# A change to a kernel

A Trainium2 kernel in Tile. Each change is traced through the code before it is run; then its result is given, and at the end why.

## The inputs

From the reference program:

~~~python
D_MODEL = 2048
BATCH = 1
SEQ = 1024
DEPTH = 1
D_MIX = D_MODEL
POOL_WIDTH = D_MIX // 2
N_POOL_GROUPS = 4
POOL_GROUP_WIDTH = POOL_WIDTH // N_POOL_GROUPS
POOL_WINDOWS = (2, 4, 8, 16)
ATTN_WIDTH = D_MIX - POOL_WIDTH
HEAD_DIM = 128
N_HEADS = ATTN_WIDTH // HEAD_DIM
N_KV_HEADS = 2
HEAD_GROUP = N_HEADS // N_KV_HEADS
IDX_HEADS = 16
IDX_DIM = 64
TOPK_MAX = 256
ATTN_BLOCK = 128
N_BUCKETS = 32
MAX_DISTANCE = 128
N_GROUPS = 4
EXPERTS_PER_GROUP = 8
N_EXPERTS = N_GROUPS * EXPERTS_PER_GROUP
TOPK_EXPERTS = 2
D_EXPERT = D_MODEL // 4
MOE_BLOCK = 128
EPS = 1e-6
NEG_INF = -1e30
P_IN = (POOL_WIDTH + N_HEADS * HEAD_DIM + 2 * N_KV_HEADS * HEAD_DIM
        + IDX_HEADS * IDX_DIM + IDX_DIM + IDX_HEADS)
kernel_name = "hybrid_pool_dsa_hmoe_block"
_drawn_inputs = setup_inputs
def setup_inputs(seed: int = 0) -> dict:
    key = jax.random.key(seed)
    ks = jax.random.split(key, 20)
    f32 = jnp.float32
    nrm = lambda k, shape, sc: jax.random.normal(k, shape, f32) * sc
    return {
        "x": nrm(ks[0], (BATCH, SEQ, D_MODEL), 1.0),
        "c": nrm(ks[1], (BATCH, D_MODEL), 1.0),
        "w_ada": nrm(ks[2], (DEPTH, D_MODEL, 6 * D_MODEL), 0.5 * D_MODEL ** -0.5),
        "b_ada": nrm(ks[3], (DEPTH, 6 * D_MODEL), 0.02),
        "g_mix": 1.0 + nrm(ks[4], (DEPTH, D_MODEL), 0.05),
        "w_in": nrm(ks[5], (DEPTH, D_MODEL, P_IN), D_MODEL ** -0.5),
        "w_pool": nrm(ks[6], (DEPTH, N_POOL_GROUPS, POOL_GROUP_WIDTH, POOL_GROUP_WIDTH), POOL_GROUP_WIDTH ** -0.5),
        "pool_scale": 1.0 + nrm(ks[7], (DEPTH, POOL_WIDTH), 0.1),
        "rel_bias": nrm(ks[8], (N_BUCKETS, N_HEADS), 0.5),
        "w_out": nrm(ks[9], (DEPTH, D_MIX, D_MODEL), D_MIX ** -0.5),
        "g_ffn": 1.0 + nrm(ks[10], (DEPTH, D_MODEL), 0.05),
        "w_group": nrm(ks[11], (DEPTH, D_MODEL, N_GROUPS), D_MODEL ** -0.5),
        "b_group": nrm(ks[12], (DEPTH, N_GROUPS), 0.01),
        "w_router": nrm(ks[13], (DEPTH, D_MODEL, N_EXPERTS), D_MODEL ** -0.5),
        "b_router": nrm(ks[14], (DEPTH, N_EXPERTS), 0.01),
        "w_gate": nrm(ks[15], (DEPTH, N_EXPERTS, D_MODEL, D_EXPERT), D_MODEL ** -0.5),
        "w_up": nrm(ks[16], (DEPTH, N_EXPERTS, D_MODEL, D_EXPERT), D_MODEL ** -0.5),
        "w_down": nrm(ks[17], (DEPTH, N_EXPERTS, D_EXPERT, D_MODEL), D_EXPERT ** -0.5),
        "g_final": 1.0 + nrm(ks[18], (D_MODEL,), 0.05),
    }
def setup_inputs(seed=0):
    import zlib
    import numpy as np
    out = dict(_drawn_inputs(seed))
    spreads = {}
    factors = {'g_mix': 3.957, 'rel_bias': 4.409, 'g_ffn': 3.101, 'b_group': 8.0, 'b_router': 8.0}
    for name, (base, spread) in spreads.items():
        noise = np.random.default_rng([zlib.crc32(name.encode()), seed]).standard_normal(out[name].shape)
        drawn = base * np.exp(spread * noise) if base else spread * noise
        out[name] = __import__('jax').numpy.asarray(drawn.astype(out[name].dtype))
    for name, factor in factors.items():
        out[name] = (out[name] * factor).astype(out[name].dtype)
    return out
~~~

## The kernel

This version passes the check below. Parts that the changes do not touch are left out, as marked.

~~~python
import math
from collections import deque
from contextlib import ExitStack
import concourse.bass as bass
import concourse.tile as tile
from concourse import mybir
from concourse._compat import with_exitstack
F32 = mybir.dt.float32
F32R = mybir.dt.float32r
BF16 = mybir.dt.bfloat16
I32 = mybir.dt.int32
AF = mybir.ActivationFunctionType
OP = mybir.AluOpType
AX = mybir.AxisListType
PSUM = bass.MemoryType.PSUM
DRAM = bass.MemoryType.DRAM
P = 128
D = 2048
KT = D // P
S = 1024
HT = 512
NB = S // P
# ... lines 23 to 27 left out
CAP, CAP2, NBIG = 112, 64, 16
NE = 32
# ... lines 30 to 36 left out
def t5_steps():
    out, nxt = [], 1
    for rel in range(16, 129):
        b = int(math.log(rel / 16) / math.log(8) * 16 + 1e-9)
        while nxt <= b and nxt <= 15:
# ... lines 42 to 44 left out
class Later:
# ... lines 46 to 50 left out
    def pump(self, amount):
        self.credit += amount
        while self.q and self.credit > 0:
            c, fn = self.q.popleft()
# ... lines 55 to 58 left out
    def drain(self):
        while self.q:
            self.q.popleft()[1]()
@with_exitstack
def hybrid_block(ctx, tc, x, c, w_ada, b_ada, g_mix, w_in, w_pool, pool_scale, rel_bias, w_out,
# ... lines 64 to 71 left out
    def scratch(name, shape, dt=F32):
        return dram.tile(shape, dt, name=name)
    qT_d = [scratch(f"qT_d{i}", [1024, S]) for i in range(2)]
    yT_d = scratch("yT_d", [1024, S])
    oT_d = scratch("oT_d", [1024, S])
    kT_d = [scratch(f"kT_d{i}", [256, S]) for i in range(2)]
    v_d = [scratch(f"v_d{i}", [S, 256]) for i in range(2)]
# ... lines 79 to 85 stand in the diff
    last = tc.keep_in_program_order
    def mm_ps():
        return psum.tile([P, 512], F32, name="mm", bufs=4)
    def tr_ps():
        return psum.tile([P, 512], F32, name="tr", bufs=4)
    def split(hi, lo, src, pin=None):
        for i in (nc.scalar.copy(hi, src), nc.vector.tensor_sub(lo, src, hi.bitcast(F32))):
            if pin:
                pin(i)
    def mm3(o, a, b, first, final, pin=None):
        i = nc.tensor.matmul(o, a[0], b[0], start=first, stop=False)
        if pin:
            pin(i)
        nc.tensor.matmul(o, a[0], b[1], start=False, stop=False)
        nc.tensor.matmul(o, a[1], b[0], start=False, stop=final)
    ident = cst.tile([P, P], F32, name="ident")
    before = cst.tile([P, P], BF16, name="before")
# ... lines 103 to 106 left out
    pid = cst.tile([P, 1], F32, name="pid")
    nc.gpsimd.iota(pid, pattern=[[0, 1]], base=0, channel_multiplier=1,
                   allow_small_or_imprecise_dtypes=True)
    def rstd(r, ss):
        n = r.shape[-1]
        nc.vector.tensor_scalar(r, ss, 1.0 / D, EPS, op0=OP.mult, op1=OP.add)
# ... lines 113 to 117 left out
        nc.vector.tensor_scalar(z, z, -0.5, 1.5, op0=OP.mult, op1=OP.add)
# ... lines 119 to 131 left out
    with ExitStack() as es:
# ... lines 133 to 135 left out
        for hf in (1, 0):
# ... lines 137 to 142 left out
        wst = es.enter_context(tc.tile_pool(name="wst", bufs=2))
# ... lines 144 to 146 left out
        nc.gpsimd.iota(jp, pattern=[[1, P]], base=0, channel_multiplier=-1)
        nc.vector.tensor_scalar(ident, jp, 0.0, None, op0=OP.is_equal)
        nc.vector.tensor_scalar(before, jp, 0.0, None, op0=OP.is_gt)
        def evt():
            return ev.tile([P, 528], F32, name="ev")
        def load_w(col0, k0, nk, w):
            wt = max(w, P)
            raw = wst.tile([P, nk, wt], F32, name="wraw")
# ... lines 155 to 175 left out
        def tick(rate, at, of, fill, cols=1):
# ... lines 177 to 180 left out
        def col(col0, rate, fill=(), bank=mm_ps, by_half=False, ps=None, width=P, pin=None, t0=0):
            ps = ps or [bank(), bank()]
            fill = list(fill)
# ... lines 184 to 198 left out
        def key(g, fill=()):
# ... lines 200 to 212 left out
        def pool_mix(pl, g, wp, ps, bank):
            w = WIN[g]
            wph, wpl = wp
            us, zs = {}, [None, None]
# ... lines 217 to 223 left out
            def mix(hf, i):
# ... lines 225 to 247 left out
                if hf == 0:
                    cn = sm.tile([P, 16], F32, name="cn")
                    nc.gpsimd.iota(cn, pattern=[[1, 16]], base=1, channel_multiplier=0,
                                   allow_small_or_imprecise_dtypes=True)
# ... lines 252 to 257 left out
        def pair(g, bank, rate=0, fill=(), before=None):
            fill = list(fill)
# ... lines 260 to 277 left out
        def pool_fill(g, wp, ps, pl, bank, at=(1, 8, 11, 14, 22, 26)):
# ... lines 279 to 293 left out
        for t in range(NB):
# ... lines 295 to 306 left out
            for k2 in range(KT // 2):
                pt = tr_ps()
# ... lines 309 to 326 left out
        for hf in range(2):
# ... lines 328 to 338 left out
        def scaled(k_):
# ... lines 340 to 342 left out
            pa = tr_ps()
# ... lines 344 to 424 left out
        ps = pair(3, mm_ps, before=ahead)
# ... lines 426 to 428 left out
        ps = pair(2, tr_ps, fill=f)
# ... lines 430 to 432 left out
        ps = col(C_KI, RATE, f, width=80)
# ... lines 434 to 547 left out
        with e1:
            ix = e1.enter_context(tc.tile_pool(name="ix", bufs=1, reuse_waits="tile"))
# ... lines 550 to 575 left out
            def score(m, ps):
                held = {}
                def stack(a, hf):
                    r0 = a * 64
# ... lines 580 to 607 left out
            for m in range(8):
                fill = score(m, nxt)
# ... lines 610 to 615 left out
            for b in range(NB):
                dg = sc[b][:, b * P:(b + 1) * P]
                nc.gpsimd.affine_select(dg, dg, pattern=[[-1, P]], compare_op=OP.is_ge, fill=NEG,
                                        base=0, channel_multiplier=1)
            topk(range(2, NB), (6, 7))
        with ExitStack() as e1:
# ... lines 622 to 634 left out
            def bucket():
# ... lines 636 to 640 left out
                nc.gpsimd.iota(rl, pattern=[[-1, 384]], base=255, channel_multiplier=0,
                               allow_small_or_imprecise_dtypes=True)
# ... lines 643 to 654 left out
            def value(hf):
# ... lines 656 to 663 left out
                for t in range(0, 4, 2):
# ... lines 665 to 668 left out
                    r0 = hf * HT + t * P
# ... lines 670 to 696 left out
    def pool_of(es, name):
        return es.enter_context(tc.tile_pool(name=name, bufs=1, reuse_waits="tile"))
    wp0 = [pool_of(wo1, f"wo0_{i}") for i in range(4)]
    wp1 = wo1.enter_context(tc.tile_pool(name="wo1", bufs=1, reuse_waits="tile"))
    def out_chunk(k0, n4, pool):
        raw = wp1.tile([P, 2, 512], F32, name="oraw", bufs=2)
# ... lines 703 to 715 left out
    with ExitStack() as es:
        kv = es.enter_context(tc.tile_pool(name="kv", bufs=1, reuse_waits="tile"))
        lg = es.enter_context(tc.tile_pool(name="lg", bufs=1, reuse_waits="tile"))
# ... lines 719 to 737 left out
        def probs(b, g):
# ... lines 739 to 742 left out
            for hh in range(4):
# ... lines 744 to 748 left out
                st = lg.tile([P, 3], F32, name="st", bufs=4)
# ... lines 750 to 771 left out
        def weigh(b, g, pr):
            po = tr_ps()
            for s_ in range(b + 1):
                pt = tr_ps()
# ... lines 776 to 787 left out
        def row_load(i):
            r, ns = i // 4, slice(i % 4 * 512, (i % 4 + 1) * 512)
            a = at.tile([P, 512], F32, name="ra", bufs=2)
            nc.sync.dma_start(a, acc_d[r * P:(r + 1) * P, ns])
            accs[i] = a
        def row_sum(i):
            r, n0 = i // 4, i % 4 * 512
            ro = at.tile([P, 512], F32, name="ro")
            nc.sync.dma_start(ro[0:1, :], b_ada[(r + 2) * D + n0:(r + 2) * D + n0 + 512].rearrange("(o n) -> o n", o=1))
            pa = tr_ps()
            last(nc.tensor.matmul(pa[:32, :], ones, accs.pop(i), start=True, stop=True))
            nc.vector.tensor_add(ro[0:1, :], ro[0:1, :], pa[0:1, :])
# ... lines 800 to 803 left out
        for i, (b, g) in enumerate(order):
# ... lines 805 to 824 left out
    def row_bc(t, src):
        last(nc.sync.dma_start(t, bass.AP(tensor=src.tensor, offset=src.offset, ap=[[0, P], [1, src.shape[-1]]])))
    rt = ctx.enter_context(tc.tile_pool(name="rt", bufs=1, side="right", reuse_waits="tile"))
    oh = rt.tile([P, 2, NB, NE], F32, name="oh")
    gt = rt.tile([P, 2, NB], F32, name="gt")
    rk = rt.tile([P, 2, NB], F32, name="rk")
    cnt = rt.tile([P, NE], F32, name="cnt")
# ... lines 832 to 837 stand in the diff
        wp3 = [pool_of(es, f"wo3_{i}") for i in range(4)]
        wo = es.enter_context(tc.tile_pool(name="wo", bufs=1, reuse_waits="tile"))
        gt1 = wo.tile([P, D], F32, name="gt1")
        a2 = wo.tile([P, D], F32, name="a2")
        sh2 = wo.tile([P, D], F32, name="sh2")
        wr = wo.tile([P, KT, 36], F32, name="wr")
        br = wo.tile([P, 36], F32, name="br")
# ... lines 845 to 851 stand in the diff
            return wo.tile([P, 512], F32, name="we", bufs=3)
        def small(name, *shape):
            return wo.tile([P, *shape], F32, name=name, bufs={"ssq": 2, "lg": 2, "m": 4}.get(name, 1))
        def bc(ap, *shape):
            return ap.to_broadcast([P, *shape])
        def mixed(a):
            return a.rearrange("t (p k) -> t k p", k=4)
        def tiled(a):
            return a.rearrange("t (k p) -> t k p", k=4)
        def mod_rows():
            r1, r2, g2 = [wo.tile([P, D], F32, name="g", bufs=4) for _ in range(3)]
            row_bc(r1, row_d[1])
            row_bc(r2, row_d[2])
            row_bc(g2, g_ffn)
            for c0 in range(0, D, 512):
                cs_ = slice(c0, c0 + 512)
# ... lines 868 to 873 stand in the diff
                nc.tensor.transpose(pt[:, j * P:(j + 1) * P], src[:, j * P:(j + 1) * P], ident)
            hT = wo.tile([P, 4, P], F32, name="h2T", bufs=2)
            nc.scalar.copy(hT, pt.rearrange("p (a b) -> p a b", b=P))
            return hT
        def logits(po, hT, n4):
            for j in range(4):
                nc.tensor.matmul(po, hT[:, j, :], wr[:, n4 * 4 + j, :], start=(j == 0), stop=(j == 3))
        def rows_of(t, src):
            last(nc.sync.dma_start(t, src.rearrange("(k p) -> k p", p=P)))
        def const_logits():
            po = tr_ps()
            for n4 in range(4):
                logits(po[:, n4 * 36:(n4 + 1) * 36], columns(sh2[:, n4 * 512:(n4 + 1) * 512]), n4)
            for n4 in range(4):
                nc.vector.tensor_add(br, br, po[:, n4 * 36:(n4 + 1) * 36])
        def first_max(dst, val, n):
            m, tmp, m2 = small("m", 4), small(f"tmp{n}", 4, n), small("m2", 4)
            nc.vector.tensor_reduce(m, val, axis=AX.X, op=OP.max)
            nc.vector.tensor_tensor(tmp, val, bc(m[:, :, None], 4, n), op=OP.is_equal)
            nc.vector.tensor_tensor(tmp, tmp, bc(nm[:, None, NE - n:], 4, n), op=OP.mult)
# ... lines 894 to 907 stand in the diff
            g4, e32 = lg[:, :, :4], lg[:, :, 4:].rearrange("p t (g e) -> p t g e", g=NG)
            o4 = small("o4", 4, 4)
            mg = first_max(o4, g4, 4)
            ex, sx = small("ex", 4, 4), small("sx", 4)
            nc.vector.tensor_tensor(ex, g4, bc(mg[:, :, None], 4, 4), op=OP.subtract)
            nc.scalar.activation(ex, ex, AF.Exp)
            nc.vector.tensor_scalar(o4, o4, 1.0, -NEG, op0=OP.subtract, op1=OP.mult)
            em = small("em", 4, NE)
            for t in range(4):
                nc.vector.tensor_tensor(em[:, t, :].rearrange("p (g e) -> p g e", g=NG), e32[:, t],
                                        bc(o4[:, t, :, None], NG, 8), op=OP.add)
            m1 = first_max(oh[:, 0, ht, :], em, NE)
            nc.vector.tensor_reduce(sx, ex, axis=AX.X, op=OP.add)
            nc.vector.scalar_tensor_tensor(em, oh[:, 0, ht, :], GONE, em, op0=OP.mult, op1=OP.add)
            m2 = first_max(oh[:, 1, ht, :], em, NE)
# ... lines 923 to 925 left out
            nc.vector.scalar_tensor_tensor(g0, d2, 1.0, sx, op0=OP.add, op1=OP.mult)
            nc.vector.reciprocal(gt[:, 0, ht], g0)
            nc.vector.tensor_mul(gt[:, 1, ht], gt[:, 0, ht], d2)
        def tables(hf):
            ht = slice(hf * 4, hf * 4 + 4)
            ab = abs_[hf]
            nc.vector.tensor_add(ab, oh[:, 0, ht, :], oh[:, 1, ht, :])
            pp = tr_ps()
            for t in range(4):
                seen = [abs_[i // 4][:, i % 4, :] for i in range(hf * 4 + t)]
                for i, v in enumerate(seen):
# ... lines 937 to 943 stand in the diff
                nc.vector.tensor_tensor(scr, pp[:, :P].rearrange("p (t e) -> p t e", e=NE), oh[:, j, ht, :], op=OP.mult)
                nc.vector.tensor_reduce(rk[:, j, ht], scr, axis=AX.X, op=OP.add)
                nc.vector.tensor_tensor(sel[:, j], bc(slot[:, None, :], 4, P), bc(rk[:, j, ht, None], 4, P),
                                        op=OP.is_equal)
# ... lines 948 to 967 stand in the diff
                q = nc.tensor.matmul(pc[:, :NE], onesb, abs_[i // 4][:, i % 4, :], start=(i == 0), stop=(i == NB - 1))
                if i == 0:
                    last(q)
            nc.vector.tensor_copy(cnt, pc[:, :NE])
        def accum(mix, ps, n4, k_from, k_to, mid=None):
            late = 4 if k_to == KT else 0
            for k0 in range(k_from, k_to - late, 2):
# ... lines 975 to 977 left out
                for t in range(4):
                    tt = slice(t * P, (t + 1) * P)
# ... lines 980 to 982 left out
            if late:
                cks = [out_chunk(KT - 4, n4, wp2), out_chunk(KT - 2, n4, wp1)]
                for t in range(4):
                    tt = slice(t * P, (t + 1) * P)
# ... lines 987 to 990 left out
        def load_x(hf, st, n4):
            ns = slice(n4 * 512, (n4 + 1) * 512)
            for t in range(4):
                xc = st["x"][n4, t] = wo.tile([P, 512], F32, name="xc", bufs=8)
                r0 = (hf * 4 + t) * P
                last(nc.sync.dma_start(xc, x[r0:r0 + P, ns]))
        def residual(hf, st, ps, n4):
            ns = slice(n4 * 512, (n4 + 1) * 512)
            for t in range(4):
                fast = nc.vector if hf and n4 == 3 else nc.gpsimd
                r0 = (hf * 4 + t) * P
                e = wot()
                nc.vector.tensor_mul(e, ps[t], gt1[:, ns])
                x1 = st["x"].pop((n4, t))
                fast.tensor_add(x1, x1, e)
                e2_ = wot()
                nc.scalar.activation(e2_, x1, AF.Square, accum_out=st["ssq"][:, t, n4:n4 + 1])
# ... lines 1008 to 1013 stand in the diff
            for t in range(4):
                logits(po[:, t * 36:(t + 1) * 36], columns(st["g"][t][:, n4 * 512:(n4 + 1) * 512]), n4)
            pv = po[:, :144].rearrange("p (t n) -> p t n", n=36)
            if n4 == 0:
                nc.vector.tensor_copy(st["lg"], pv)
            else:
# ... lines 1020 to 1032 stand in the diff
            mix = [load_mix(hf, k, (wp0 + wp3)[k // 2]) for k in range(KT)]
            st = {"x": {}, "g": [None] * 4, "ssq": small("ssq", 4, 4), "lg": small("lg", 4, 36)}
            banks = [[(tr_ps if n4 % 2 else mm_ps)() for _ in range(4)] for n4 in range(2 if hf == 0 else 0)]
            for n4 in range(len(banks)):
                accum(mix, banks[n4], n4, 0, 8)
            for n4 in range(4):
                if n4 < len(banks):
                    ps = banks[n4]
                    accum(mix, ps, n4, 8, KT)
                else:
                    ps = [mm_ps() for _ in range(4)]
                    accum(mix, ps, n4, 0, KT, (lambda: score(st, n4 - 1)) if hf and n4 else None)
                load_x(hf, st, n4)
                if hf == 0 and n4 == 0:
                    row_bc(gt1, row_d[0])
                    mod_rows()
                    for c4 in range(4):
                        for w, cs_ in ((w_group, slice(0, 4)), (w_router, slice(4, 36))):
                            last(nc.sync.dma_start(wr[:, c4 * 4:c4 * 4 + 4, cs_], w[c4 * 512:(c4 + 1) * 512, :]
# ... lines 1052 to 1056 left out
                if n4 >= 2 or hf:
# ... lines 1058 to 1060 left out
                    if hf == 0 and n4 == 2:
                        const_logits()
                        score(st, 0)
                    if n4 and not hf:
                        score(st, n4 - 1)
                residual(hf, st, ps, n4)
            if hf == 0:
                def pend(st=st):
                    score(st, 3)
                    finish(0, st)
            else:
                score(st, 3)
                finish(1, st)
    wo1.close()
    def gather(A, idx, rows=CAP, fill=False):
# ... lines 1076 to 1107 stand in the diff
            yield xT
    def weight_chunks(wg, wu, wd):
        for w in (wg, wu):
            for k0 in range(0, KT, 4):
                yield w[k0 * P:(k0 + 4) * P, :].rearrange("(p k) n -> p k n", k=4)
        for k in range(4):
            yield wd[k * P:(k + 1) * P, :].rearrange("p (a n) -> p a n", n=512)
    def load(A, src):
        raw = A.raw()
# ... lines 1117 to 1122 stand in the diff
            split(hi, lo, raw[:, i:i + 2, :], pin)
            out += [(hi[:, j, :], lo[:, j, :]) for j in range(2)]
            pin = None
        return out
    def hidden(A, chunks, xh, xl, nxt=None):
        pgu = []
        for _ in range(2):
            ps, k = mm_ps(), 0
            for k0 in range(0, KT, 4):
                for w in halves(A, chunks()):
                    mm3(ps, (xh[:, k, :], xl[:, k, :]), w, k == 0, k == KT - 1)
                    k += 1
            pgu.append(ps)
        wd0 = halves(A, chunks())
# ... lines 1137 to 1140 left out
        res = list(nxt())[-1] if nxt else None
        pt = tr_ps()
        for k in range(4):
            nc.tensor.transpose(pt[:, k * P:(k + 1) * P], sg[:, k * P:(k + 1) * P], ident)
        ah, al = A.ah(), A.al()
        split(ah, al, pt.rearrange("p (a b) -> p a b", b=P))
        return ah, al, wd0, res
    def gated(y, py, gate, gt2, n4):
        ns = slice(n4 * 512, (n4 + 1) * 512)
        nc.vector.scalar_tensor_tensor(y[:, ns], py, gate, gt2[:, ns], op0=OP.mult, op1=OP.mult)
    def expert(A, chunks, gt2, cols, gate, nxt=None):
        ah, al, w, res = hidden(A, chunks, *cols, nxt)
        py = [mm_ps() for _ in range(4)]
        for k in range(4):
            if k:
                w = halves(A, chunks(), last if k == 1 else None)
# ... lines 1157 to 1162 left out
    def few(A, chunks, gt2, xT, gate, nxt):
        pf = tr_ps()
        sums = [A.sg(), A.us()]
        sig, aT = A.sig(), A.aT()
        def fold(i):
            for f in range(4):
                nc.tensor.matmul(pf[:, (i * 4 + f) * CAP2:(i * 4 + f + 1) * CAP2], sums[i][:, f * P:(f + 1) * P], folds,
                                 start=True, stop=True)
        for i in range(2):
            ps, k = mm_ps(), 0
            for k0 in range(0, KT, 4):
                raw = chunks()
                for j in range(4):
                    h = k % 2 * CAP2
                    nc.tensor.matmul(ps[h:h + CAP2, :], xT[:, k, :], raw[:, j, :], start=(k < 2), stop=(k >= KT - 2))
                    k += 1
                if i == 1 and k0 == 4:
                    fold(0)
                    nc.scalar.activation(sig, pf[:, :4 * CAP2], AF.Sigmoid)
                    nc.vector.tensor_mul(sig, sig, pf[:, :4 * CAP2])
            nc.scalar.copy(sums[i][:, :256], ps[:, :256])
# ... lines 1184 to 1188 left out
        nc.vector.tensor_mul(aT.rearrange("p a b -> p (a b)"), sig, pf[:, 4 * CAP2:])
        for res in steps:
            pass
        py = [mm_ps() for _ in range(2)]
        for k in range(4):
            raw = chunks()
            for n4 in range(4):
                h = n4 % 2 * CAP2
                nc.tensor.matmul(py[n4 // 2][h:h + CAP2, :], aT[:, k, :], raw[:, n4, :], start=(k == 0), stop=(k == 3))
        y = A.y()
        for n4 in range(4):
            h, ns = slice(n4 % 2 * CAP2, n4 % 2 * CAP2 + CAP2), slice(n4 * 512, (n4 + 1) * 512)
            nc.vector.scalar_tensor_tensor(y[:CAP2, ns], py[n4 // 2][h, :], gate[h], gt2[h, ns], op0=OP.mult, op1=OP.mult)
        return y, res
    def scatter(y, idx, rows=CAP):
        nc.gpsimd.indirect_dma_start(out=ya_d, out_offset=bass.IndirectOffsetOnAxis(ap=idx[:rows], axis=0),
                                     in_=y[:rows], in_offset=None, compute_op=OP.add,
                                     bounds_check=S - 1, oob_is_err=False)
    class Tiles:
        def __init__(self, x, raws, bufs):
            self.x, self.raws, self.bufs, self.n, self.h = x, raws, bufs, 0, 0
            self.m = self.halves = None
        def xg(self):
# ... lines 1212 to 1217 stand in the diff
            return self.x.tile([P, 4, P], F32R, name="ah")
        def aT(self):
            return self.x.tile([P, 4, CAP2], F32, name="aT", tag="ah")
        def al(self):
            return self.m.tile([P, 4, P], F32R, name="al")
        def sig(self):
            return self.m.tile([P, 4 * CAP2], F32, name="sig", tag="al")
        def xh(self):
            return self.m.tile([P, KT, P], F32R, name="xh")
        def xT(self):
            return self.m.tile([P, KT, CAP2], F32, name="xT", tag="xh")
        def xl(self):
            return self.m.tile([P, KT, P], F32R, name="xl")
        def y(self):
            return self.m.tile([P, D], F32, name="y", bufs=self.bufs)
        def raw(self):
            self.n += 1
            pool, bufs = self.raws[(self.n - 1) % len(self.raws)]
            return pool.tile([P, 4, 512], F32, name="raw", bufs=bufs)
        def hilo(self):
            self.h += 1
            pool, bufs = self.halves[(self.h - 1) % len(self.halves)]
# ... lines 1240 to 1252 stand in the diff
    mx = pool_of(mo_, "mx")
    mh = pool_of(mo_, "mh")
    r47 = [pool_of(mo_, f"raw{i}") for i in range(4, 8)]
    mg = pool_of(mo_, "mg")
    A = Tiles(mx, [(p_, 1) for p_ in r03 + r47 + [mx]], 2)
    gt2 = mg.tile([P, D], F32, name="gt2")
    spread(gt2, gt2r)
    def weights_of(r):
        if r == 0:
            return weight_chunks(w_gate[0], w_up[0], w_down[0])
        e = nc.values_load(ordi[0:1, r:r + 1], engines=[mybir.EngineType.SP], min_val=0, max_val=NE - 1)
        return weight_chunks(*[w[bass.ds(e, 1)].rearrange("o a b -> (o a) b") for w in (w_gate, w_up, w_down)])
    seq = [0, NBIG, NBIG + 1]
    for r in range(1, NBIG - 1):
        seq += [r, r + NBIG + 1]
    seq.append(NBIG - 1)
    assert sorted(seq) == list(range(NE))
# ... lines 1270 to 1278 stand in the diff
    NOV = 24
# ... lines 1280 to 1291 stand in the diff
        flag = ov.tile([NE, NE], BF16, name="flag")
        cap = ov.tile([P, NE], F32, name="cap")
        nc.vector.scalar_tensor_tensor(key, cnt, float(NE), kb, op0=OP.mult, op1=OP.add)
        nc.vector.scalar_tensor_tensor(own, key[:NE], 1.0, ident[:NE, :NE], op0=OP.mult, op1=OP.mult,
                                       accum_out=place[:, 0:1])
        nc.vector.tensor_scalar(own, key[:NE], place[:, 0:1], 0.0, op0=OP.is_gt, op1=OP.add, accum_out=place[:, 1:2])
        nc.vector.tensor_scalar(place[:, 2:3], place[:, 1:2], float(NBIG), None, op0=OP.is_ge)
# ... lines 1299 to 1322 stand in the diff
        oj = ov.tile([P, NOV], F32, name="oj")
        oi = ov.tile([P, NOV], I32, name="oi")
        nc.gpsimd.iota(od, pattern=[[1, NOV]], base=0, channel_multiplier=0, allow_small_or_imprecise_dtypes=True)
        nov = nc.values_load(ni[0:1, 0:1], min_val=0, max_val=NOV - 1)
        with tc.For_i(0, nov, 1) as it:
            with ExitStack() as e2:
# ... lines 1329 to 1334 stand in the diff
                nc.vector.tensor_tensor(le, le, nb[:, None, :].to_broadcast([P, NOV, NE]), op=OP.mult)
                nc.vector.tensor_reduce(oj, le, axis=AX.X, op=OP.add)
                nc.vector.tensor_sub(oj, od, oj)
                nc.vector.tensor_scalar(oi, oe_, float(NE - 1), None, op0=OP.min)
                ej = lp.tile([P, 3], F32, name="ej")
                nc.vector.tensor_copy(ej[:, 0:1], oe_[:, bass.ds(it, 1)])
                nc.vector.tensor_copy(ej[:, 2:3], oj[:, bass.ds(it, 1)])
                ex_ = nc.values_load(oi[0:1, bass.ds(it, 1)], engines=[mybir.EngineType.SP], min_val=0,
                                     max_val=NE - 1)
                oh1 = lp.tile([P, NE], F32, name="oh1")
# ... lines 1345 to 1351 stand in the diff
                        scr = lp.tile([P, NE], F32, name="oscr")
                        mm_ = lp.tile([P, 2], F32, name="omm")
                        nc.vector.scalar_tensor_tensor(scr, oh1, 1.0, oh[:, j, t, :], op0=OP.mult, op1=OP.mult,
                                                       accum_out=mm_[:, 0:1])
                        nc.vector.tensor_sub(mm_[:, 1:2], rk[:, j, t:t + 1], ej[:, 1:2])
                        sel = lp.tile([P, P], F32, name="osel")
                        nc.vector.tensor_scalar(sel, slot, mm_[:, 1:2], mm_[:, 0:1], op0=OP.is_equal, op1=OP.mult)
# ... lines 1359 to 1376 stand in the diff
                scatter(y, ix)
    m = pool_of(mo_, "mo")
# ... lines 1379 to 1396 stand in the diff
        return early.popleft() if early else load(A, next(srcs))
    def gather_of(i):
        return gather(A, pidx[:, seq[i]:seq[i] + 1], CAP if seq[i] < NBIG else CAP2, i == 1)
# ... lines 1400 to 1406 stand in the diff
        y, cols = (expert if big else few)(A, chunks, gt2, cols, pgat[:, r:r + 1], nxt)
        scatter(y, pidx[:, r:r + 1], CAP if big else CAP2)
    r_last = seq[-1]
    ah, al, w, _ = hidden(A, chunks, *cols)
    ids, pick = A.xg()[:, :S], A.xg().bitcast(F32R)[:, :S]
    sid = m.tile([P, 1], F32, name="sid")
    nc.gpsimd.iota(ids, pattern=[[1, S]], base=0, channel_multiplier=0, allow_small_or_imprecise_dtypes=True)
    nc.vector.tensor_copy(sid, pidx[:, r_last:r_last + 1])
    nc.vector.tensor_scalar(pick, ids, sid, None, op0=OP.is_equal)
    wd = [chunks() for _ in range(3)]
    xts = []
    for t in range(NB):
        xts.append(A.raw().rearrange("p a n -> p (a n)"))
        nc.sync.dma_start(xts[t], ya_d[t * P:(t + 1) * P, :])
    ss = m.tile([P, NB, 4], F32, name="ss")
    rr = m.tile([P, NB, 4], F32, name="rr")
    ys = []
    py = [mm_ps() for _ in range(4)]
    for k in range(4):
        if k:
            w = halves(A, wd[k - 1], last if k == 1 else None)
        for n4 in range(4):
            mm3(py[n4], (ah[:, k, :], al[:, k, :]), w[n4], k == 0, k == 3)
    gf = A.xg()
# ... lines 1431 to 1438 left out
    def add_rows(t, n4):
        ns = slice(n4 * 512, (n4 + 1) * 512)
        pz = (mm_ps if n4 > 1 else tr_ps)()
        for i, v in enumerate(ys[n4]):
            nc.tensor.matmul(pz, pick[:CAP, t * P:(t + 1) * P], v[:CAP], start=(i == 0), stop=(i == 1))
        last(nc.vector.tensor_add(xts[t][:, ns], xts[t][:, ns], pz))
        nc.scalar.activation(A.sg(), xts[t][:, ns], AF.Square, accum_out=ss[:, t, n4:n4 + 1])
# ... lines 1446 to 1459 left out
        last(nc.vector.scalar_tensor_tensor(z, y_, y_, v, op0=OP.mult, op1=OP.mult))
# ... lines 1461 to 1502 left out
~~~

## The check

Each version is built for the chip and then run in the instruction-level simulator with its race detector on. The run must end, and the outputs must be finite and agree with the reference within bounds. A version can fail by a data race, a semaphore race, a deadlock, NaN or inf, wrong values, a read of memory that it has not written, or a refusal by the build. The simulator fills memory that was never written with NaN and refuses most reads of bytes that still belong to an earlier tile. Tile gives a tile its slot at its first write; tiles of one tag take their slots in the order in which the code first writes them, while other ready work may be reordered; a deadlock over slots is found when the kernel is built.

## Change 1, to the kernel above

~~~diff
--- before.py
+++ after.py
@@ -79,7 +79,7 @@
     tb_d = scratch("tb_d", [NH, P * 384])
     row_d = scratch("row_d", [4, D])
     acc_d = scratch("acc_d", [4 * P, D])
-    h2_d = scratch("h2_d", [S, D])
+    h2_d = scratch("h2_d", [S + 1, D])
     ya_d = scratch("ya_d", [S, D])
     cst = ctx.enter_context(tc.tile_pool(name="cst", bufs=1))
     psum = ctx.enter_context(tc.tile_pool(name="psum", bufs=1, space=PSUM))
@@ -832,6 +832,10 @@
     sidx = rt.tile([P, NE], I32, name="sidx")
     sidf = rt.tile([P, NE], F32, name="sidf")
     sgat = rt.tile([P, NE], F32, name="sgat")
+    srs = rt.tile([P, NE], F32, name="srs")
+    rtok = rt.tile([P, NB], F32, name="rtok")
+    shift_in = rt.tile([P, 1], F32, name="shift_in")
+    nc.vector.tensor_scalar(shift_in, pid, 0.0, None, op0=OP.is_equal)
     gt2r, gfr = [rt.tile([KT, P], F32, name=n) for n in ("gt2r", "gfr")]
     with ExitStack() as es:
         wp2 = pool_of(es, "wo2")
@@ -845,7 +849,7 @@
         nm = wo.tile([P, NE], F32, name="nm")
         slot = wo.tile([P, P], F32, name="slot")
         tokn = wo.tile([P, NB], F32, name="tokn")
-        nc.gpsimd.iota(slot, pattern=[[1, P]], base=0, channel_multiplier=0, allow_small_or_imprecise_dtypes=True)
+        nc.gpsimd.iota(slot, pattern=[[1, P]], base=-1, channel_multiplier=0, allow_small_or_imprecise_dtypes=True)
         nc.gpsimd.iota(nm, pattern=[[-1, NE]], base=NE, channel_multiplier=0, allow_small_or_imprecise_dtypes=True)
         nc.gpsimd.iota(tokn, pattern=[[P, NB]], base=-S, channel_multiplier=1, allow_small_or_imprecise_dtypes=True)
         def wot():
@@ -868,6 +872,7 @@
                 nc.gpsimd.tensor_copy(tiled(sh2[:, cs_]), mixed(r1[:, cs_]))
                 nc.vector.scalar_tensor_tensor(tiled(a2[:, cs_]), mixed(r2[:, cs_]), 1.0, mixed(g2[:, cs_]), op0=OP.add,
                                                op1=OP.mult)
+            nc.sync.dma_start(h2_d[S:S + 1, :], sh2[0:1, :])
         def columns(src):
             pt = tr_ps()
             for j in range(4):
@@ -894,14 +899,14 @@
             nc.vector.tensor_reduce(m2, tmp, axis=AX.X, op=OP.max)
             nc.vector.tensor_tensor(dst, tmp, bc(m2[:, :, None], 4, n), op=OP.is_equal)
             return m
-        tb0 = wo.tile([P, 96], F32, name="tb0")
+        tb0 = wo.tile([P, P], F32, name="tb0")
         abs_ = [wo.tile([P, 4, NE], BF16, name=f"ab{hf}") for hf in range(2)]
         def router(hf, st):
             ht = slice(hf * 4, hf * 4 + 4)
             ss, r = small("ss", 4), small("r", 4)
             nc.vector.tensor_reduce(ss, st["ssq"], axis=AX.X, op=OP.add)
             rstd(r, ss)
-            st["r"] = r
+            nc.gpsimd.tensor_copy(rtok[:, ht], r)
             lg = st["lg"]
             nc.vector.tensor_tensor(lg, lg, bc(r[:, :, None], 4, 36), op=OP.mult)
             nc.vector.tensor_tensor(lg, lg, bc(br[:, None, :], 4, 36), op=OP.add)
@@ -937,7 +942,7 @@
                     nc.tensor.matmul(pp[:, t * NE:(t + 1) * NE], onesb, v, start=(i == 0), stop=False)
                 nc.tensor.matmul(pp[:, t * NE:(t + 1) * NE], before, ab[:, t, :], start=not seen, stop=True)
             sel = wo.tile([P, 2, 4, P], F32, name="sel")
-            rv = [wo.tile([P, 512], F32, name="rv", tag="xc", bufs=8)[:, :384].rearrange("p (t a e) -> p t a e", t=4, a=3)
+            rv = [wo.tile([P, 512], F32, name="rv", tag="xc", bufs=8).rearrange("p (t a e) -> p t a e", t=4, a=4)
                   for _ in range(2)]
             for j in range(2):
                 scr = small("scr", 4, NE)
@@ -948,20 +953,22 @@
                 nc.vector.tensor_tensor(rv[j][:, :, 0, :], oh[:, j, ht, :], bc(tokn[:, ht, None], 4, NE), op=OP.mult)
                 nc.vector.tensor_tensor(rv[j][:, :, 1, :], oh[:, j, ht, :], bc(gt[:, j, ht, None], 4, NE), op=OP.mult)
                 nc.scalar.copy(rv[j][:, :, 2, :], oh[:, j, ht, :])
+                nc.gpsimd.tensor_tensor(rv[j][:, :, 3, :], oh[:, j, ht, :], bc(rtok[:, ht, None], 4, NE), op=OP.mult)
             pa = tr_ps()
             for i in range(8):
                 j, t = i // 4, i % 4
-                nc.tensor.matmul(pa[:, :96], sel[:, j, t, :], rv[j][:, t].rearrange("p a b -> p (a b)"),
+                nc.tensor.matmul(pa[:, :P], sel[:, j, t, :], rv[j][:, t].rearrange("p a b -> p (a b)"),
                                  start=(i == 0), stop=(i == 7))
             if hf == 0:
-                nc.vector.tensor_copy(tb0, pa[:, :96])
+                nc.vector.tensor_copy(tb0, pa[:, :P])
                 return
             dmp = small("dmp", NE)
-            nc.vector.tensor_add(tb0, tb0, pa[:, :96])
-            nc.vector.tensor_scalar(dmp, tb0[:, 64:], -1.0, 1.0, op0=OP.mult, op1=OP.add)
+            nc.vector.tensor_add(tb0, tb0, pa[:, :P])
+            nc.vector.tensor_scalar(dmp, tb0[:, 64:96], -1.0, 1.0, op0=OP.mult, op1=OP.add)
             nc.vector.tensor_scalar(dmp, dmp, pid, float(S), op0=OP.mult, op1=OP.add)
             nc.vector.tensor_add(sidf, dmp, tb0[:, :32])
             nc.vector.tensor_copy(sidx, sidf)
+            nc.vector.tensor_copy(srs, tb0[:, 96:])
             nc.vector.tensor_copy(sgat, tb0[:, 32:64])
             pc = tr_ps()
             for i in range(NB):
@@ -1008,6 +1015,7 @@
                 if n4 == 0:
                     st["g"][t] = wo.tile([P, D], F32, name="g", bufs=4)
                 fast.tensor_mul(tiled(st["g"][t][:, ns]), mixed(x1), tiled(a2[:, ns]))
+                nc.sync.dma_start(h2_d[r0:r0 + P, ns], st["g"][t][:, ns])
                 nc.sync.dma_start(ya_d[r0:r0 + P, ns], x1)
         def score(st, n4):
             po = tr_ps()
@@ -1020,13 +1028,6 @@
                 nc.vector.tensor_add(st["lg"], st["lg"], pv)
         def finish(hf, st):
             router(hf, st)
-            for t in range(4):
-                g = st["g"][t]
-                nc.scalar.mul(g, g, st["r"][:, t:t + 1])
-                for ns, eng in ((slice(0, 512), nc.vector), (slice(512, D), nc.gpsimd)):
-                    eng.tensor_add(g[:, ns], g[:, ns], sh2[:, ns])
-                r0 = (hf * 4 + t) * P
-                nc.sync.dma_start(h2_d[r0:r0 + P, :], g)
             tables(hf)
         pend = None
         for hf in range(2):
@@ -1076,32 +1077,38 @@
         xg = A.xg()
         if fill:
             nc.gpsimd.memset(xg, 0.0)
+            nc.sync.dma_start(xg[0:1, :], h2_d[S:S + 1, :])
         nc.gpsimd.indirect_dma_start(out=xg[:rows], out_offset=None, in_=h2_d,
                                      in_offset=bass.IndirectOffsetOnAxis(ap=idx[:rows], axis=0),
                                      bounds_check=S - 1, oob_is_err=False)
         return xg
-    def columns_in_steps(A, xg, pin=None):
-        xh, xl = A.xh(), A.xl()
+    def scale_of(A, col, n=P):
+        r = A.scale()
+        nc.vector.tensor_scalar(r[:, :n], ident[:, :n], col, shift_in, op0=OP.mult, op1=OP.add)
+        return r[:, :n]
+    def columns_in_steps(A, xg, col, pin=None):
+        xh, xl, r = A.xh(), A.xl(), scale_of(A, col)
         for k4 in range(4):
             pt = tr_ps()
             for j in range(4):
                 k = k4 * 4 + j
-                i = nc.tensor.transpose(pt[:, j * P:(j + 1) * P], xg[:, k * P:(k + 1) * P], ident)
+                i = nc.tensor.matmul(pt[:, j * P:(j + 1) * P], xg[:CAP, k * P:(k + 1) * P], r[:CAP, :], start=True,
+                                     stop=True)
                 if pin and k == 0:
                     pin(i)
             ks = slice(k4 * 4, k4 * 4 + 4)
             split(xh[:, ks, :], xl[:, ks, :], pt.rearrange("p (a b) -> p a b", b=P))
             yield xh, xl
-    def columns_of(A, xg):
-        return list(columns_in_steps(A, xg))[-1]
-    def few_columns_in_steps(A, xg, pin=None):
-        xT = A.xT()
+    def columns_of(A, xg, col):
+        return list(columns_in_steps(A, xg, col))[-1]
+    def few_columns_in_steps(A, xg, col, pin=None):
+        xT, r = A.xT(), scale_of(A, col, CAP2)
         for k8 in range(2):
             pt = tr_ps()
             for j in range(8):
                 k = k8 * 8 + j
-                i = nc.tensor.transpose(pt[:, j * CAP2:(j + 1) * CAP2], xg[:CAP2, k * P:(k + 1) * P],
-                                        ident[:CAP2, :CAP2])
+                i = nc.tensor.matmul(pt[:, j * CAP2:(j + 1) * CAP2], xg[:CAP2, k * P:(k + 1) * P], r[:CAP2, :], start=True,
+                                     stop=True)
                 if pin and k == 0:
                     pin(i)
             nc.scalar.copy(xT[:, k8 * 8:k8 * 8 + 8, :], pt.rearrange("p (a b) -> p a b", b=CAP2))
@@ -1117,6 +1124,8 @@
         nc.sync.dma_start(raw, src)
         return raw
     def halves(A, raw, pin=None):
+        if isinstance(raw, list):
+            return raw
         out = []
         for i in (0, 2):
             hi, lo = A.hilo()
@@ -1212,6 +1221,8 @@
             return self.x.tile([P, D], F32, name="xg", bufs=self.bufs)
         def sg(self):
             return self.x.tile([P, DE], F32, name="sg")
+        def scale(self):
+            return self.x.tile([P, P], F32, name="scale")
         def us(self):
             return self.m.tile([P, DE], F32, name="us")
         def ah(self):
@@ -1240,13 +1251,11 @@
             return [pool.tile([P, 2, 512], F32R, name=n, bufs=bufs) for n in ("hi", "lo")]
     def spread(dst, row):
         for c4 in range(4):
-            ps = tr_ps()
+            ps = mm_ps()
             for j in range(4):
-                i = nc.tensor.matmul(ps[:, j * P:(j + 1) * P],
-                                     ident[:KT, c4 * 4 + j:c4 * 4 + j + 1].to_broadcast([KT, P]), row,
-                                     start=True, stop=True)
-                if c4 + j == 0:
-                    last(i)
+                nc.tensor.matmul(ps[:, j * P:(j + 1) * P],
+                                 ident[:KT, c4 * 4 + j:c4 * 4 + j + 1].to_broadcast([KT, P]), row,
+                                 start=True, stop=True)
             nc.scalar.copy(dst[:, c4 * 512:(c4 + 1) * 512], ps)
     mo_ = ctx.enter_context(ExitStack())
     r03 = [pool_of(mo_, f"raw{i}") for i in range(4)]
@@ -1270,9 +1279,12 @@
     srcs = (c_ for r in seq for c_ in weights_of(r))
     early = deque(load(A, next(srcs)) for _ in range(9))
     x0 = gather(A, sidx[:, 0:1], fill=True)
+    A.halves = [(mh, 2), (mh, 2)]
+    early[0] = halves(A, early[0])
     ordi = mg.tile([1, NE], I32, name="ordi")
     pidx = mg.tile([P, NE], I32, name="pidx")
     pgat = mg.tile([P, NE], F32, name="pgat")
+    prs = mg.tile([P, NE], F32, name="prs")
     folds = mg.tile([P, CAP2], F32, name="folds")
     moved = mg.tile([NE, NE], F32, name="moved")
     nc.gpsimd.tensor_add(folds, ident[:, :CAP2], ident[:, CAP2:])
@@ -1280,12 +1292,12 @@
     with ExitStack() as es:
         ov = pool_of(es, "ov")
         slot = ov.tile([P, P], F32, name="slot")
-        nc.gpsimd.iota(slot, pattern=[[1, P]], base=0, channel_multiplier=0, allow_small_or_imprecise_dtypes=True)
+        nc.gpsimd.iota(slot, pattern=[[1, P]], base=-1, channel_multiplier=0, allow_small_or_imprecise_dtypes=True)
         ei = ov.tile([P, NE], F32, name="ei")
         kb = ov.tile([P, NE], F32, name="kb")
         nc.gpsimd.iota(ei, pattern=[[1, NE]], base=0, channel_multiplier=0, allow_small_or_imprecise_dtypes=True)
         nc.gpsimd.iota(kb, pattern=[[-1, NE]], base=NE - 1, channel_multiplier=0, allow_small_or_imprecise_dtypes=True)
-        nc.gpsimd.memset(kb[:, 0:1], float(2 * S * NE))
+        nc.vector.memset(kb[:, 0:1], float(2 * S * NE))
         key = ov.tile([P, NE], F32, name="key")
         own = ov.tile([NE, NE], F32, name="own")
         place = ov.tile([NE, 3], F32, name="place")
@@ -1299,24 +1311,21 @@
         nc.vector.tensor_scalar(flag, ident[:NE, :NE], place[:, 2:3], None, op0=OP.mult)
         pk = tr_ps()
         last(nc.tensor.matmul(pk[:, :NE], onesb[:NE, :], flag, start=True, stop=True))
-        nc.vector.tensor_scalar(cap, pk[:, :NE], float(CAP2 - CAP), float(CAP), op0=OP.mult, op1=OP.add)
+        nc.vector.tensor_scalar(cap, pk[:, :NE], float(CAP2 - CAP), float(CAP - 1), op0=OP.mult, op1=OP.add)
         nc.vector.tensor_scalar(moved, ei[:NE], place[:, 1:2], None, op0=OP.is_equal)
         over = ov.tile([P, NE], F32, name="over")
         nc.vector.tensor_sub(over, cnt, cap)
+        NJ = -(-(S - CAP2) // (CAP - 1)) + 1
+        thr = ov.tile([P, NJ], F32, name="thr")
+        nc.gpsimd.iota(thr, pattern=[[CAP - 1, NJ]], base=0, channel_multiplier=0, allow_small_or_imprecise_dtypes=True)
+        past = ov.tile([P, NE, NJ], F32, name="past")
+        nf = ov.tile([P, 1], F32, name="nf")
+        ni = ov.tile([P, 1], I32, name="ni")
+        nc.vector.tensor_tensor(past, over[:, :, None].to_broadcast([P, NE, NJ]),
+                                thr[:, None, :].to_broadcast([P, NE, NJ]), op=OP.is_gt)
+        nc.vector.tensor_reduce(nf, past.rearrange("p e j -> p (e j)"), axis=AX.X, op=OP.add)
+        nc.vector.tensor_copy(ni, nf)
         nb = ov.tile([P, NE], F32, name="nb")
-        nc.vector.tensor_scalar(nb, over, 0.0, None, op0=OP.is_gt)
-        for j in range(1, -(-(S - CAP2) // CAP)):
-            nc.vector.scalar_tensor_tensor(nb, over, float(j * CAP), nb, op0=OP.is_gt, op1=OP.add)
-        ce = nb
-        d = 1
-        while d < NE:
-            c2 = ov.tile([P, NE], F32, name=f"ce{d}")
-            nc.vector.tensor_copy(c2[:, :d], ce[:, :d])
-            nc.vector.tensor_add(c2[:, d:], ce[:, d:], ce[:, :NE - d])
-            ce = c2
-            d *= 2
-        ni = ov.tile([P, 1], I32, name="ni")
-        nc.vector.tensor_copy(ni, ce[:, NE - 1:NE])
         le = ov.tile([P, NOV, NE], F32, name="le")
         od = ov.tile([P, NOV], F32, name="od")
         oe_ = ov.tile([P, NOV], F32, name="oe")
@@ -1329,6 +1338,15 @@
                 lp = e2.enter_context(tc.tile_pool(name="lp", bufs=1))
                 B = Tiles(lp, [(lp, 1)], 1)
                 B.m, B.halves = lp, [(lp, 1)]
+                nc.vector.tensor_reduce(nb, past, axis=AX.X, op=OP.add)
+                ce = nb
+                d = 1
+                while d < NE:
+                    c2 = lp.tile([P, NE], F32, name=f"ce{d}")
+                    nc.vector.tensor_copy(c2[:, :d], ce[:, :d])
+                    nc.vector.tensor_add(c2[:, d:], ce[:, d:], ce[:, :NE - d])
+                    ce = c2
+                    d *= 2
                 nc.vector.tensor_tensor(le, ce[:, None, :].to_broadcast([P, NOV, NE]),
                                         od[:, :, None].to_broadcast([P, NOV, NE]), op=OP.is_le)
                 nc.vector.tensor_reduce(oe_, le, axis=AX.X, op=OP.add)
@@ -1345,7 +1363,7 @@
                 scr = lp.tile([P, NE], F32, name="oscr")
                 nc.vector.tensor_scalar(oh1, ei, ej[:, 0:1], None, op0=OP.is_equal)
                 nc.vector.scalar_tensor_tensor(scr, oh1, 1.0, cap, op0=OP.mult, op1=OP.mult, accum_out=ej[:, 1:2])
-                nc.vector.scalar_tensor_tensor(ej[:, 1:2], ej[:, 2:3], float(CAP), ej[:, 1:2], op0=OP.mult, op1=OP.add)
+                nc.vector.scalar_tensor_tensor(ej[:, 1:2], ej[:, 2:3], float(CAP - 1), ej[:, 1:2], op0=OP.mult, op1=OP.add)
                 pt_ = tr_ps()
                 for t in range(NB):
                     for j in range(2):
@@ -1359,18 +1377,20 @@
                         rv = lp.tile([P, 4], F32, name="orv")
                         nc.vector.tensor_scalar(rv[:, 0:1], pid, float(t * P - S), None, op0=OP.add)
                         nc.vector.tensor_copy(rv[:, 1:2], gt[:, j, t:t + 1])
-                        nc.vector.memset(rv[:, 2:4], 1.0)
+                        nc.vector.memset(rv[:, 2:3], 1.0)
+                        nc.vector.tensor_copy(rv[:, 3:4], rtok[:, t:t + 1])
                         nc.tensor.matmul(pt_[:, :4], sel, rv, start=(t == 0 and j == 0),
                                          stop=(t == NB - 1 and j == 1))
-                od_ = lp.tile([P, 4], F32, name="odm")
+                od_ = lp.tile([P, 5], F32, name="odm")
                 ix = lp.tile([P, 1], I32, name="oix")
                 nc.vector.tensor_copy(od_[:, 1:2], pt_[:, 1:2])
                 nc.vector.tensor_scalar(od_[:, 2:3], pt_[:, 2:3], -1.0, 1.0, op0=OP.mult, op1=OP.add)
                 nc.vector.tensor_scalar(od_[:, 3:4], od_[:, 2:3], pid, float(S), op0=OP.mult, op1=OP.add)
                 nc.vector.tensor_add(ix, od_[:, 3:4], pt_[:, 0:1])
+                nc.vector.tensor_copy(od_[:, 4:5], pt_[:, 3:4])
                 g2_ = lp.tile([P, D], F32, name="og2")
                 row_bc(g2_, row_d[3])
-                cols = columns_of(B, gather(B, ix, fill=True))
+                cols = columns_of(B, gather(B, ix, fill=True), od_[:, 4:5])
                 parts = iter(list(weight_chunks(*[w[bass.ds(ex_, 1)].rearrange("o a b -> (o a) b")
                                                   for w in (w_gate, w_up, w_down)])))
                 y, _ = expert(B, lambda: load(B, next(parts)), g2_, cols, od_[:, 1:2])
@@ -1379,18 +1399,19 @@
     A.m, A.halves = m, [(mh, 2), (mh, 2), (m, 2), (m, 2)]
     A.raws += [(m, 4)] * 4
     early.extend(load(A, next(srcs)) for _ in range(3))
-    cols = columns_of(A, x0)
-    flip = A.us()[:NE, :2 * P].rearrange("e (a p) -> e a p", p=P)
+    cols = columns_of(A, x0, srs[:, 0:1])
+    flip = A.us()[:NE, :3 * P].rearrange("e (a p) -> e a p", p=P)
     pt = tr_ps()
-    for i, t in enumerate((sidf, sgat)):
+    for i, t in enumerate((sidf, sgat, srs)):
         nc.tensor.transpose(pt[:NE, i * P:(i + 1) * P], t, ident)
-    nc.scalar.copy(flip, pt[:NE, :2 * P].rearrange("e (a p) -> e a p", p=P))
+    nc.scalar.copy(flip, pt[:NE, :3 * P].rearrange("e (a p) -> e a p", p=P))
     pm = tr_ps()
-    for i in range(2):
+    for i in range(3):
         nc.tensor.matmul(pm[:, i * NE:(i + 1) * NE], flip[:, i, :], moved, start=True, stop=True)
-    nc.tensor.matmul(pm[:NE, 2 * NE:3 * NE], pid[:NE, 0:1].to_broadcast([NE, NE]), moved, start=True, stop=True)
-    nc.vector.tensor_copy(ordi, pm[0:1, 2 * NE:3 * NE])
+    nc.tensor.matmul(pm[:NE, 3 * NE:4 * NE], pid[:NE, 0:1].to_broadcast([NE, NE]), moved, start=True, stop=True)
+    nc.vector.tensor_copy(ordi, pm[0:1, 3 * NE:4 * NE])
     nc.vector.tensor_copy(pidx, pm[:, :NE])
+    nc.vector.tensor_copy(prs, pm[:, 2 * NE:3 * NE])
     nc.vector.tensor_copy(pgat, pm[:, NE:2 * NE])
     nc.vector.tensor_copy(pgat[CAP2:, NBIG:], pm[:CAP2, NE + NBIG:2 * NE])
     def chunks():
@@ -1400,7 +1421,8 @@
     xgs = deque([gather_of(1)])
     for i in range(NE - 1):
         def nxt(i=i):
-            yield from (columns_in_steps if seq[i + 1] < NBIG else few_columns_in_steps)(A, xgs.popleft(), last)
+            yield from (columns_in_steps if seq[i + 1] < NBIG else few_columns_in_steps)(
+                A, xgs.popleft(), prs[:, seq[i + 1]:seq[i + 1] + 1], last)
             if i + 2 < NE:
                 xgs.append(gather_of(i + 2))
         big, r = seq[i] < NBIG, seq[i]
~~~

### Trace

1. Hunks in order.
- `h2_d` gains row S; new `srs`, `rtok`, `shift_in` (1 on partition 0).
- Router `slot` iota starts at -1; `sh2[0:1]` goes to `h2_d[S]`.
- `tb0` grows from 96 to 128 columns; `rtok[:, ht]` takes `r`; `rv` gains a fourth plane; `srs` is `tb0[:, 96:]`.
- `residual` stores unscaled `g` to `h2_d`; the scaling loop in `finish` goes.
- `gather` with `fill` loads row S into `xg[0:1]`; transposes become matmuls against `scale_of`.
- `halves` passes lists through; new tag `scale`; `spread` moves to `mm_ps`.
- `early[0]` is split early; new `prs`.
- Overflow: `slot` base -1, `cap` lowered by one, new `thr` and `past`, prefix sum inside the loop, `rv[:, 3:4]`, `od_[:, 4:5]`.
- `flip` and `pm` carry three tables.

2. Slot shift. Rank k matches `slot` column k+1, so partition 0 of `pa` is zero in all planes. There `dmp` = 1·pid + S = 1024 and `sidf` = 1024, above `bounds_check=S - 1`, so gather and scatter skip it. A filled slot p has `dmp` = S and `sidf` = S + (token − S). An empty slot p gives 1024 + p, also skipped. Gate and `srs` are 0 on empty slots.

3. Matmul against `r`. `r[p, m]` = `ident[p, m]`·col[p] + `shift_in[p]`: row 0 is all ones since col[0] = 0, and row p holds the rstd on its diagonal. The output is out[d, m] = xg[0, d] + xg[m, d]·rstd[m], the old `g·r + sh2`, provided `xg[0]` holds `sh2`. The shapes are lhsT [112,128], rhs [112,128], out [128,128]; in the small form [64,128] and [64,64], eight to a bank. Each is its own start/stop group. Both pointer scalars are fp32 and start at partition 0. `sh2` and `g` share the `tiled` layout, as the removed add showed.

4. Who writes `xg[0]` for each gather? `x0` is tile 0 with `fill=True`. `gather_of(1)` is tile 1 with `i == 1`. With `bufs=self.bufs` = 2, these occupy the two slots. Tiles 2 to 31 have `fill` false, and the indirect DMA skips partition 0 (index 1024). Tile 2 takes the slot of tile 0, so physically row 0 still holds `sh2`, and tile 31 likewise through the chain.

5. Is that a read of bytes belonging to an earlier tile? Under its own name, tile 2 never has row 0 written by data. The destination pattern `out=xg[:rows]` names partition 0, though, so the question is whether skipped rows count as written. The passing version settles this with a run, not by analogy. There `xg[:CAP2, ...]` was read by the transposes of small experts, on unfilled tiles, with 2048 assignments over 32 experts. The 16 smallest average below 64, so skipped rows inside `[:rows]` were read and accepted. The big transposes even read rows 112 to 127, outside the gather's pattern. Partition 0 is one more skipped row inside the declared range, and reads now stop at `[:CAP]` or `[:CAP2]`.

6. Stale values. Rows skipped in a later gather hold zeros or earlier finite `h2_d` rows. Their col is 0, so they add 0 to their column. No NaN enters the sum over partitions, since both slots were fully set by `memset(xg, 0.0)`. The later `ids`, `pick` and `gf` tiles overwrite row 0 only after the last gather, being later tiles of the tag.

7. Ordering on a filled tile. The order is gpsimd memset, sync DMA to `xg[0:1]`, then the indirect DMA over `xg[:rows]`. These are overlapping writes to one tile, and Tile adds the waits. The read of `h2_d[S]` follows its write in `mod_rows` through the DRAM tile. `in_=h2_d` spans S+1 rows, all written by then: 8 × 4 chunks from `residual` plus row S. The removed loop carried the writes of `h2_d` and the last reads of `g`. Now the `g` slot is released after its DMA reads and `score`, both tracked.

8. `rtok` and tables. `router` writes `rtok[:, ht]` before `tables` reads it. GpSimd operands `oh`, `rtok` and `rv` are all SBUF. Both are Pool instructions on matching partitions. `rv` is 4·4·32 = 512 columns, the whole tile, with all four planes written. `rv[j][:, t]` is 128 wide, matching `pa[:, :P]`. `dmp` reads `64:96` and `srs` reads `96:128`.

9. Capacities. Big: `cap` = 111, for slots 1 to 111 inside `[:112]`. Small: −48 + 111 = 63, for slots 1 to 63. For a small expert, ranks from 63 up sit in rows 64 and above, which are not gathered. `pgat[CAP2:, NBIG:]` mirrors rows 0 to 63 as before. `NJ` = ceil(960/111) + 1 = 9 + 1 = 10, and `thr` = 0, 111, …, 999. `over` is at most 1024 − 63 = 961, below 999. `past` summed over j gives ceil(over/111), and `nf` sums all experts.

10. Overflow trips. Trip offset `ej[1]` = oj·111 + cap, and `sel` matches rank − offset against −1…126. Does column 0 catch anything? With oj = 0 and cap = 111, rank 110 gives −1 and matches column 0. So partition 0 can carry a real token that the main pass also handles. Then `ix[0]` is valid, the gather overwrites the `sh2` row, col[0] ≠ 0, and the scatter adds that token too. This holds whenever a trip runs, since `over > 0` means rank cap−1 exists. The printed lines show no mask on column 0.

11. Does a trip run? It needs an expert with count above 111 among the top 16 by key, or above 63 among the lower 16. `kb[:, 0:1]` forces expert 0 to place 0, so place 16 is roughly the median expert. The mean count is 64. The logits are scaled by `g_ffn` ≈ 3.1, and `sh2` adds a per-expert constant. With c ~ 1, the shift has std below 0.5, so the constant logit has std below 0.5 against a token std above 3. That ratio of at most about 0.15σ moves a group's share by at most roughly 15 to 20 % and an expert's share within its group by at most about 20 %. Counts then spread at most about 64 ± 18, including sampling noise. A count of 112 is at least about 2.7σ, at most roughly a 10 to 15 % event over 32 experts. The 17th largest must reach 64, while the median of a right-skewed spread lies near 61 to 63. A trip is possible but somewhat less likely than none.

12. Remaining places. `A.halves` = two `mh` entries before `halves(A, early[0])`, two `hilo` calls on `bufs` 2. `A.h` = 2 then selects the `m` pools, and `hidden` receives the list first. `A.us()` is 512 wide against 384 used. `pt` uses 384 columns and `pm` uses 128. The new tiles add under 3 KiB per partition; the total cannot be formed from the printed lines. `nb` is written inside the loop before `le` reads it.

13. Weighing. No fault is certain on every run. First in rank is wrong values from step 10, which depends on the routing counts of step 11. Second is a refused read of `xg[0]` on unfilled tiles, the riskiest new access, closed by `out=xg[:rows]` and the fills at `x0` and `i == 1`. The forecast is a narrow pass.

Verdict before the run: it passes the check (chance of passing: 56 in 100).

### Result

The version passed the check.

## Why change 1 passed

A near version read memory that it had not written, or went out of bounds:

~~~text
RuntimeError: Attempt to read data for sbuf tensor xg_16006 (id: 3098) accessed memory that's potentially conflicting with
  - xg_15090 (line 1220, id: 2882)
~~~

From that version to this one (the hunks that bear on the fault; 5 others are left out):

~~~diff
--- before.py
+++ after.py
@@ -835,7 +835,6 @@
     srs = rt.tile([P, NE], F32, name="srs")
     rtok = rt.tile([P, NB], F32, name="rtok")
-    rows_in, shift_in = [rt.tile([P, 1], F32, name=n) for n in ("rows_in", "shift_in")]
-    nc.vector.tensor_scalar(rows_in, pid, float(CAP), None, op0=OP.is_lt)
-    nc.vector.tensor_scalar(shift_in, pid, float(CAP), None, op0=OP.is_equal)
+    shift_in = rt.tile([P, 1], F32, name="shift_in")
+    nc.vector.tensor_scalar(shift_in, pid, 0.0, None, op0=OP.is_equal)
     gt2r, gfr = [rt.tile([KT, P], F32, name=n) for n in ("gt2r", "gfr")]
     with ExitStack() as es:
@@ -851,5 +850,5 @@
         slot = wo.tile([P, P], F32, name="slot")
         tokn = wo.tile([P, NB], F32, name="tokn")
-        nc.gpsimd.iota(slot, pattern=[[1, P]], base=0, channel_multiplier=0, allow_small_or_imprecise_dtypes=True)
+        nc.gpsimd.iota(slot, pattern=[[1, P]], base=-1, channel_multiplier=0, allow_small_or_imprecise_dtypes=True)
         nc.gpsimd.iota(nm, pattern=[[-1, NE]], base=NE, channel_multiplier=0, allow_small_or_imprecise_dtypes=True)
         nc.gpsimd.iota(tokn, pattern=[[P, NB]], base=-S, channel_multiplier=1, allow_small_or_imprecise_dtypes=True)
@@ -1079,5 +1078,5 @@
         if fill:
             nc.gpsimd.memset(xg, 0.0)
-            nc.sync.dma_start(xg[CAP:CAP + 1, :], h2_d[S:S + 1, :])
+            nc.sync.dma_start(xg[0:1, :], h2_d[S:S + 1, :])
         nc.gpsimd.indirect_dma_start(out=xg[:rows], out_offset=None, in_=h2_d,
                                      in_offset=bass.IndirectOffsetOnAxis(ap=idx[:rows], axis=0),
@@ -1094,5 +1093,6 @@
             for j in range(4):
                 k = k4 * 4 + j
-                i = nc.tensor.matmul(pt[:, j * P:(j + 1) * P], xg[:, k * P:(k + 1) * P], r, start=True, stop=True)
+                i = nc.tensor.matmul(pt[:, j * P:(j + 1) * P], xg[:CAP, k * P:(k + 1) * P], r[:CAP, :], start=True,
+                                     stop=True)
                 if pin and k == 0:
                     pin(i)
@@ -1108,5 +1108,6 @@
             for j in range(8):
                 k = k8 * 8 + j
-                i = nc.tensor.matmul(pt[:, j * CAP2:(j + 1) * CAP2], xg[:, k * P:(k + 1) * P], r, start=True, stop=True)
+                i = nc.tensor.matmul(pt[:, j * CAP2:(j + 1) * CAP2], xg[:CAP2, k * P:(k + 1) * P], r[:CAP2, :], start=True,
+                                     stop=True)
                 if pin and k == 0:
                     pin(i)
~~~

The riskiest access is the shift row of `xg` on tiles that `fill` never touches. Outside the overflow loop, which fills its own tile, only `x0` and `gather_of(1)` receive `h2_d[S:S + 1, :]`; with `bufs` 2, later tiles inherit those bytes.

The near version kept that row at `xg[CAP:CAP + 1, :]` and read `xg[:, k * P:(k + 1) * P]`, all 128 partitions. The gather names only `xg[:rows]`: 112 rows, or 64 for a small expert. The rest of an unfilled tile still belonged to the slot's earlier tile, matching the message that pairs `xg_16006` with `xg_15090`. The reader is not named; likely one of these matmuls.

This version puts the row at `xg[0:1, :]` and reads `xg[:CAP, ...]` and `xg[:CAP2, ...]`, inside `out=xg[:rows]`. `base=-1` on the router `slot` gives partition 0 index 1024, past `bounds_check=S - 1`, so the gather leaves `sh2` in place.

The rule comes from the message and the check: most reads must stay within bytes written under the tile's own name. The pass shows that skipped rows inside the gather's pattern count. The passing kernel's transpose also read `xg[:, ...]` whole; its protection is not printed, likely its being a transpose. Not run on a chip.

The trace in hindsight. Step 5 decided it: partition 0 lies inside `out=xg[:rows]` and "reads now stop at `[:CAP]` or `[:CAP2]`". No step's conclusion is shown false. Its side remark on transposes reading rows 112 to 127 does not seem to extend to matmuls, as the near run suggests. So its claim that the earlier pass "settles this with a run, not by analogy" was too strong: those reads were transposes too, and transposes passed even outside the gather's pattern. The result settles that skipped rows count as written. Step 10's fault, which step 13 ranked first, stands in this version: with `base=-1`, rank `cap` − 1 matches column 0 on an expert's first overflow trip. The pass suggests no trip ran; an overflowing input is not run. Step 11 rested on guessed count spreads, and step 12's space total could not be formed from the printed lines.

To carry over. When a transpose of a gathered tile becomes a matmul, or a constant row is left in a rotating slot for later tiles, compare the partitions the reader takes with the partitions in each tile's own `out=` range. When a slot iota shifts its base, test which rank reaches the reserved column on every path that uses it.
